# Scheduling pass over the decoder step: layer-norm statistics folding, warm-up matmuls after each norm, earlier PSUM bank release, unrolled FFN pair loop, reordered weight splitting

A Trainium2 kernel in raw Bass, reviewed for correctness before it was run.

## The reference

~~~python
import jax, jax.numpy as jnp
from jax import lax
import numpy as np
D_MODEL = 1024
BATCH = 1
SEQ = 256
DEPTH = 2
DEC_BATCH = 8
DEC_SEQ = 4
PAST_LEN = 2048
PAGE_SIZE = 128
N_MEM = 256
D_CONV = D_MODEL // 2
CONV_K = 3
LRU_WIDTH = D_MODEL // 2
LRU_BLOCKS = 8
LRU_BLOCK = LRU_WIDTH // LRU_BLOCKS
LRU_CONV_K = 4
LRU_C = 8.0
ATT_HEADS = 4
ATT_HEAD_DIM = 128
ATT_WIDTH = ATT_HEADS * ATT_HEAD_DIM
N_BRANCH = 3
D_FF = 2816
IN_SPLITS = [D_CONV, D_CONV, D_CONV, LRU_WIDTH, LRU_WIDTH, ATT_WIDTH, N_BRANCH * D_MODEL]
IN_COLS = sum(IN_SPLITS)
IN_OFFSETS = [int(v) for v in np.cumsum(IN_SPLITS)[:-1]]
DN_ALPHA = (2.0 * DEPTH) ** 0.25
DN_BETA = (8.0 * DEPTH) ** -0.25
LN_EPS = 1e-5
kernel_name = "hybrid_conv_rglru_memattn_decoder_step"
def _layernorm(x, g, b):
    xf = x.astype(jnp.float32)
    mu = jnp.mean(xf, axis=-1, keepdims=True)
    var = jnp.mean(jnp.square(xf - mu), axis=-1, keepdims=True)
    y = (xf - mu) * lax.rsqrt(var + LN_EPS) * g.astype(jnp.float32) + b.astype(jnp.float32)
    return y.astype(x.dtype)
def _swiglu(x, wg, wu, wd):
    return (jax.nn.silu(x @ wg) * (x @ wu)) @ wd
def _causal_dwconv(u, buf, w):
    k = w.shape[0]
    t = u.shape[1]
    ext = jnp.concatenate([buf.astype(u.dtype), u], axis=1)
    y = ext[:, 0:t] * w[0]
    for j in range(1, k):
        y = y + ext[:, j:j + t] * w[j]
    return y, ext[:, t:]
def _block_diag(x, w):
    xs = x.reshape(x.shape[:-1] + (LRU_BLOCKS, LRU_BLOCK))
    return jnp.einsum('btnk,nkj->btnj', xs, w).reshape(x.shape)
def _lin_combine(c1, c2):
    a1, b1 = c1
    a2, b2 = c2
    return a1 * a2, a2 * b1 + b2
def _rg_lru(xc, h0, wa, ba, wx, bx, lam):
    r = jax.nn.sigmoid((_block_diag(xc, wa) + ba).astype(jnp.float32))
    i = jax.nn.sigmoid((_block_diag(xc, wx) + bx).astype(jnp.float32))
    log_a = -LRU_C * r * jax.nn.softplus(-lam.astype(jnp.float32))
    a = jnp.exp(log_a)
    b = jnp.sqrt(-jnp.expm1(2.0 * log_a)) * (i * xc.astype(jnp.float32))
    a_cum, b_cum = lax.associative_scan(_lin_combine, (a, b), axis=1)
    h = a_cum * h0.astype(jnp.float32)[:, None, :] + b_cum
    return h.astype(xc.dtype), h[:, -1].astype(h0.dtype)
def _mixer(x, k_mem, v_mem, conv_buf, lru_buf, h0, w_in, conv_w, conv_out,
           lru_conv_w, lru_conv_b, lru_wa, lru_ba, lru_wx, lru_bx, lru_lambda,
           lru_out, att_out, w_o):
    bsz, t, _ = x.shape
    z = x @ w_in
    cv, cb, cc, lx, lg, q, gl = jnp.split(z, IN_OFFSETS, axis=-1)
    u, new_conv = _causal_dwconv(cc * cv, conv_buf, conv_w)
    y_conv = (cb * u) @ conv_out
    xc, new_lru_buf = _causal_dwconv(lx, lru_buf, lru_conv_w)
    xc = xc + lru_conv_b
    h, h_last = _rg_lru(xc, h0, lru_wa, lru_ba, lru_wx, lru_bx, lru_lambda)
    y_lru = (h * jax.nn.gelu(lg)) @ lru_out
    qh = q.reshape(bsz, t, ATT_HEADS, ATT_HEAD_DIM)
    s = jnp.einsum('bthd,bmhd->bhtm', qh, k_mem).astype(jnp.float32) * (ATT_HEAD_DIM ** -0.5)
    p = jax.nn.softmax(s, axis=-1).astype(x.dtype)
    o = jnp.einsum('bhtm,bmhd->bthd', p, v_mem).reshape(bsz, t, ATT_WIDTH)
    y_att = o @ att_out
    g = jax.nn.sigmoid(gl).reshape(bsz, t, N_BRANCH, D_MODEL)
    merged = g[:, :, 0] * y_conv + g[:, :, 1] * y_lru + g[:, :, 2] * y_att
    return merged @ w_o, new_conv, new_lru_buf, h_last
def _layer(x, k_mem, v_mem, conv_buf, lru_buf, h0, W):
    (ln1_g, ln1_b, ln2_g, ln2_b, ln3_g, ln3_b,
     ffn1_wg, ffn1_wu, ffn1_wd, ffn2_wg, ffn2_wu, ffn2_wd,
     w_in, conv_w, conv_out, lru_conv_w, lru_conv_b, lru_wa, lru_ba, lru_wx, lru_bx,
     lru_lambda, lru_out, att_out, w_o) = W
    x = _layernorm(DN_ALPHA * x + 0.5 * _swiglu(x, ffn1_wg, ffn1_wu, ffn1_wd), ln1_g, ln1_b)
    m, new_conv, new_lru_buf, h_last = _mixer(
        x, k_mem, v_mem, conv_buf, lru_buf, h0, w_in, conv_w, conv_out,
        lru_conv_w, lru_conv_b, lru_wa, lru_ba, lru_wx, lru_bx, lru_lambda,
        lru_out, att_out, w_o)
    x = _layernorm(DN_ALPHA * x + m, ln2_g, ln2_b)
    x = _layernorm(DN_ALPHA * x + 0.5 * _swiglu(x, ffn2_wg, ffn2_wu, ffn2_wd), ln3_g, ln3_b)
    return x, new_conv, new_lru_buf, h_last
def setup_inputs(seed: int = 0) -> dict:
    key = jax.random.key(seed)
    ks = jax.random.split(key, 40)
    f32 = jnp.float32
    nrm = lambda k, shape, s: jax.random.normal(k, shape, f32) * s
    d = DEPTH
    u = jax.random.uniform(ks[0], (d, LRU_WIDTH), f32, 0.9, 0.999)
    a0 = u ** (1.0 / LRU_C)
    lru_lambda = jnp.log(a0) - jnp.log1p(-a0)
    return {
        "x_prompt": nrm(ks[1], (BATCH, SEQ, D_MODEL), 1.0),
        "x_sample": nrm(ks[2], (DEC_BATCH, DEC_SEQ, D_MODEL), 1.0),
        "cache_mem_k": nrm(ks[3], (d, DEC_BATCH, N_MEM, ATT_HEADS, ATT_HEAD_DIM), 1.0),
        "cache_mem_v": nrm(ks[4], (d, DEC_BATCH, N_MEM, ATT_HEADS, ATT_HEAD_DIM), DN_BETA),
        "state_conv": nrm(ks[5], (d, DEC_BATCH, CONV_K - 1, D_CONV), 1.0),
        "state_lru_conv": nrm(ks[6], (d, DEC_BATCH, LRU_CONV_K - 1, LRU_WIDTH), 1.0),
        "state_lru_h": nrm(ks[7], (d, DEC_BATCH, LRU_WIDTH), 0.5),
        "mem_prompt": nrm(ks[8], (BATCH, N_MEM, D_MODEL), 1.0),
        "ln1_g": 1.0 + nrm(ks[9], (d, D_MODEL), 0.02),
        "ln1_b": nrm(ks[10], (d, D_MODEL), 0.02),
        "ln2_g": 1.0 + nrm(ks[11], (d, D_MODEL), 0.02),
        "ln2_b": nrm(ks[12], (d, D_MODEL), 0.02),
        "ln3_g": 1.0 + nrm(ks[13], (d, D_MODEL), 0.02),
        "ln3_b": nrm(ks[14], (d, D_MODEL), 0.02),
        "ffn1_wg": nrm(ks[15], (d, D_MODEL, D_FF), D_MODEL ** -0.5),
        "ffn1_wu": nrm(ks[16], (d, D_MODEL, D_FF), D_MODEL ** -0.5),
        "ffn1_wd": nrm(ks[17], (d, D_FF, D_MODEL), DN_BETA * D_FF ** -0.5),
        "ffn2_wg": nrm(ks[18], (d, D_MODEL, D_FF), D_MODEL ** -0.5),
        "ffn2_wu": nrm(ks[19], (d, D_MODEL, D_FF), D_MODEL ** -0.5),
        "ffn2_wd": nrm(ks[20], (d, D_FF, D_MODEL), DN_BETA * D_FF ** -0.5),
        "w_in": nrm(ks[21], (d, D_MODEL, IN_COLS), D_MODEL ** -0.5),
        "conv_w": nrm(ks[22], (d, CONV_K, D_CONV), CONV_K ** -0.5),
        "conv_out": nrm(ks[23], (d, D_CONV, D_MODEL), DN_BETA * D_CONV ** -0.5),
        "lru_conv_w": nrm(ks[24], (d, LRU_CONV_K, LRU_WIDTH), LRU_CONV_K ** -0.5),
        "lru_conv_b": nrm(ks[25], (d, LRU_WIDTH), 0.02),
        "lru_wa": nrm(ks[26], (d, LRU_BLOCKS, LRU_BLOCK, LRU_BLOCK), LRU_BLOCK ** -0.5),
        "lru_ba": nrm(ks[27], (d, LRU_WIDTH), 0.02),
        "lru_wx": nrm(ks[28], (d, LRU_BLOCKS, LRU_BLOCK, LRU_BLOCK), LRU_BLOCK ** -0.5),
        "lru_bx": nrm(ks[29], (d, LRU_WIDTH), 0.02),
        "lru_lambda": lru_lambda,
        "lru_out": nrm(ks[30], (d, LRU_WIDTH, D_MODEL), DN_BETA * LRU_WIDTH ** -0.5),
        "w_k_mem": nrm(ks[31], (d, D_MODEL, ATT_WIDTH), D_MODEL ** -0.5),
        "w_v_mem": nrm(ks[32], (d, D_MODEL, ATT_WIDTH), DN_BETA * D_MODEL ** -0.5),
        "att_out": nrm(ks[33], (d, ATT_WIDTH, D_MODEL), DN_BETA * ATT_WIDTH ** -0.5),
        "w_o": nrm(ks[34], (d, D_MODEL, D_MODEL), DN_BETA * D_MODEL ** -0.5),
    }
def reference(x_prompt, x_sample, cache_mem_k, cache_mem_v, state_conv, state_lru_conv,
              state_lru_h, mem_prompt, ln1_g, ln1_b, ln2_g, ln2_b, ln3_g, ln3_b,
              ffn1_wg, ffn1_wu, ffn1_wd, ffn2_wg, ffn2_wu, ffn2_wd, w_in, conv_w,
              conv_out, lru_conv_w, lru_conv_b, lru_wa, lru_ba, lru_wx, lru_bx,
              lru_lambda, lru_out, w_k_mem, w_v_mem, att_out, w_o):
    dt = x_prompt.dtype
    bp = x_prompt.shape[0]
    weights = (ln1_g, ln1_b, ln2_g, ln2_b, ln3_g, ln3_b,
               ffn1_wg, ffn1_wu, ffn1_wd, ffn2_wg, ffn2_wu, ffn2_wd,
               w_in, conv_w, conv_out, lru_conv_w, lru_conv_b, lru_wa, lru_ba, lru_wx, lru_bx,
               lru_lambda, lru_out, att_out, w_o)
    xp = x_prompt
    xs = x_sample
    p_k, p_v, p_conv, p_lconv, p_h = [], [], [], [], []
    s_conv, s_lconv, s_h = [], [], []
    for l in range(DEPTH):
        W = tuple(w[l] for w in weights)
        k_mem = (mem_prompt @ w_k_mem[l]).reshape(bp, N_MEM, ATT_HEADS, ATT_HEAD_DIM)
        v_mem = (mem_prompt @ w_v_mem[l]).reshape(bp, N_MEM, ATT_HEADS, ATT_HEAD_DIM)
        conv0 = jnp.zeros((bp, CONV_K - 1, D_CONV), dt)
        lconv0 = jnp.zeros((bp, LRU_CONV_K - 1, LRU_WIDTH), dt)
        h0 = jnp.zeros((bp, LRU_WIDTH), dt)
        xp, nc, nl, nh = _layer(xp, k_mem, v_mem, conv0, lconv0, h0, W)
        p_k.append(k_mem)
        p_v.append(v_mem)
        p_conv.append(nc)
        p_lconv.append(nl)
        p_h.append(nh)
        xs, sc, sl, sh = _layer(xs, cache_mem_k[l], cache_mem_v[l], state_conv[l],
                                state_lru_conv[l], state_lru_h[l], W)
        s_conv.append(sc)
        s_lconv.append(sl)
        s_h.append(sh)
    return (xp, xs,
            jnp.stack(p_k), jnp.stack(p_v), jnp.stack(p_conv), jnp.stack(p_lconv), jnp.stack(p_h),
            jnp.stack(s_conv), jnp.stack(s_lconv), jnp.stack(s_h))
_drawn_inputs = setup_inputs
def setup_inputs(seed=0):
    import zlib
    import numpy as np
    out = dict(_drawn_inputs(seed))
    spreads = {}
    factors = {'cache_mem_k': 8.0, 'cache_mem_v': 8.0, 'lru_ba': 8.0, 'lru_bx': 7.072, 'att_out': 3.443}
    for name, (base, spread) in spreads.items():
        noise = np.random.default_rng([zlib.crc32(name.encode()), seed]).standard_normal(out[name].shape)
        drawn = base * np.exp(spread * noise) if base else spread * noise
        out[name] = __import__('jax').numpy.asarray(drawn.astype(out[name].dtype))
    for name, factor in factors.items():
        out[name] = (out[name] * factor).astype(out[name].dtype)
    return out
~~~

## The kernel before

This version passed the check below.

Parts that the change does not touch are left out, as marked.

~~~python
from contextlib import ExitStack
import concourse.bass as bass
from concourse import mybir
F32 = mybir.dt.float32
F32R = mybir.dt.float32r
ALU = mybir.AluOpType
ACT = mybir.ActivationFunctionType
AX_X = mybir.AxisListType.X
P = 128
HEAD = 128
BC = 256
GELU_C = 0.7978845608028654
GELU_A = 0.044715
ATANH_TERMS = 9
IDENT, CONSTS = 2, 7
ACT_STEPS, DVE_STEPS = 1, 82
def halves(K):
    cut = 4 if K > 4 else 2
    return ((0, cut), (cut, K))
class Order:
    def __init__(self, eng, sem, base):
        self.eng, self.sem, self.base, self.k = eng, sem, base, 0
    def did(self, ins):
        ins.then_inc(self.sem, 1)
# ... lines 25 to 30 left out
def hybrid_decoder_step(nc, I, O):
    L, D, FF = I["ffn1_wg"].shape
    TP = I["x_prompt"].shape[1]
    NS, TS, _ = I["x_sample"].shape
    T = TP + NS * TS
    M = I["mem_prompt"].shape[1]
    CK, DC = I["conv_w"].shape[1:]
    LK, LW = I["lru_conv_w"].shape[1:]
    AH = I["cache_mem_k"].shape[3]
    KD = D // P
    KB = DC // P
    KF = FF // P
    NT = TP // P
    MT = M // P
    assert LW == DC == AH * HEAD and TP == M == BC and KF % 2 == 0 and KD == 8 and KB == 4
    ALPHA = (2.0 * L) ** 0.25
    EPS = 1e-5
    SCALE = HEAD ** -0.5
    CG, LG_ = CK - 1 + TS, LK - 1 + TS
    CX, LX = CK - 1 + TP + NS * CG, LK - 1 + TP + NS * LG_
    CO, LO = CX - (CK - 1), LX - (LK - 1)
    CS, LS = TP + CK - 1, TP + LK - 1
    DK = (8, 8, KF - 16)
    PRE = L * 4
    PAIRS_F, PAIRS_D = KF // 2, KD // 2
    OFF_F1 = 0
    OFF_D1 = OFF_F1 + 2 * PAIRS_F
    OFF_Z = OFF_D1 + 3 * PAIRS_D
    NZ = 6 * KB // 2
    OFF_B = OFF_Z + NZ
    OFF_O = OFF_B + 3 * 2 * PAIRS_D
    OFF_F2 = OFF_O + PAIRS_D
    OFF_D2 = OFF_F2 + 2 * PAIRS_F
    NB = OFF_D2 + 3 * PAIRS_D
# ... lines 65 to 70 left out
    NPR = r
    NSC, NSL = NS * (CK - 1), NS * (LK - 1)
    NST = NSC + NSL + NS
    C_PC, C_PL, C_PH = 0, CK - 1, CK - 1 + LK - 1
    C_SC = C_PH + 1
    C_SL = C_SC + NSC
    C_SH = C_SL + NSL
    NCOL = C_SH + NS
    with ExitStack() as ctx:
        def sb(name, shape, dt=F32):
            return ctx.enter_context(nc.sbuf_tensor(name, shape, dt))
        def sem(name):
            return ctx.enter_context(nc.semaphore(name))
# ... lines 84 to 107 left out
        POOL_WORDS = 2 * KB * LX + 2 * KB * T + KB * T * 2 + KB * CX + 2 * KB * LX + 2 * T
# ... lines 109 to 168 left out
        ps = ctx.enter_context(nc.psum_tensor("ps", [P, 8, 512], F32))
# ... lines 170 to 206 left out
        def rows(w, l):
            return w[l].rearrange("(k p) n -> p k n", p=P)
        def samples(v, start, width, lo, hi):
            return v[:, :, start:start + NS * width].rearrange("p k (b w) -> p k b w", w=width)[:, :, :, lo:hi]
        def tokens(v):
            return v[:, :, TP:T].rearrange("p k (b w) -> p k b w", w=TS)
        @block.sync
        def _(sp):
# ... lines 215 to 217 left out
            for h in range(2):
                c = slice(h * D // 2, (h + 1) * D // 2)
                sp.dma_start(ms[:, :, c], I["mem_prompt"][0].rearrange("(t p) d -> p t d", p=P)[:, :, c]).then_inc(mem_in[h], 16)
            sp.dma_start(raw[:, 0, :, :], rows(I["w_k_mem"], 0)[:, :, 0:BC]).then_inc(raw_full[0], 16)
            sp.dma_start(raw[:, 1, :, :], rows(I["w_k_mem"], 0)[:, :, BC:2 * BC]).then_inc(raw_full[1], 16)
            sp.dma_start(xs[:, :, :], I["x_prompt"][0].rearrange("(t p) d -> p t d", p=P)).then_inc(x_in, 16)
            sp.dma_start(xss[:, :], I["x_sample"].rearrange("b t d -> (b t) d")).then_inc(x_in, 16)
# ... lines 225 to 322 left out
        def _(pe):
            mm = nc.tensor.matmul
            for s in (ktp, so_psum):
                pe.sem_inc(s, 2)
            def stream(n, s, K, operand, bank, start=True, stop=True, ready=None):
                for h, (k0, k1) in enumerate(halves(K)):
                    pe.wait_ge(lo_ready, 2 * n + h + 1)
# ... lines 330 to 341 left out
            def x_tiles(k):
                return xh[:, k, :], xl[:, k, :]
            def h_tiles(first):
                return lambda k: (hh[:, first + k, :], hl[:, first + k, :])
            pe.wait_ge(consts, IDENT)
            for k in range(KD):
# ... lines 348 to 352 left out
                if k % 2:
                    i.then_inc(mem_psum, 1)
            def x_transposes(k0):
                pe.wait_ge(x_in, 32)
                for k in range(k0, k0 + 4):
# ... lines 358 to 391 left out
            with pe.Fori(0, L) as l:
# ... lines 393 to 400 left out
                i.then_inc(st_psum, 1)
                def ffn(f, off_f, off_d, ln):
                    xr = l * (3 * KD) + KD * (1 + (0 if f == 0 else 2))
                    def pair(i, ready=None):
                        n = n0 + off_f + 2 * i
                        for s in range(2):
                            pe.wait_ge(drained, n + s - 1)
                            stream(n + s, s, KD, x_tiles, 2 * s, ready=ready if s == 0 else None)
                    pair(0, lambda k: pe.wait_ge(x_ready, xr - KD + k + 1))
                    with pe.Fori(1, PAIRS_F) as i:
                        pair(i)
                    for b in range(3 * PAIRS_D):
                        j, c = divmod(b, 3)
                        n = n0 + off_d + b
                        if c == 0:
                            pe.wait_ge(drained, n0 + off_d + (-1, 0, 3, 6)[j])
                        pe.wait_ge(h_ready, l * (2 * PAIRS_F) + f * PAIRS_F + (8 * c + DK[c]) // 2)
                        if b < 3 * PAIRS_D - 1:
                            stream(n, b % 2, DK[c], h_tiles(8 * c), 2 * (j % 2), start=c == 0, stop=c == 2)
                        else:
                            last_block(n, b % 2, DK[c], h_tiles(8 * c), 2 * (j % 2), False, ln)
                def last_block(n, s, K, operand, bank, start, ln, ready=None):
                    def stat(kind, tile, first=False, last=False):
                        return mm(ps[:, 4 + kind, 0:T], ones[:, :], tile, start=first, stop=last)
                    cut = halves(K)[0][1]
                    for t in range(2):
                        for k in range(K):
                            if t == 0 and k in (0, cut):
                                pe.wait_ge(lo_ready, 2 * n + (k > 0) + 1)
                            if t == 0 and ready is not None:
                                ready(k)
                            if t == 1 and k == K - 1:
                                pe.wait_ge(y_tail, l * 3 + ln + 1)
                                stat(0, y[:, KD - 2, :])
                                pe.wait_ge(sq_ready, l * 15 + 5 * ln + 4)
                                stat(1, sq[:, 0, :])
                            mh, ml = operand(k)
                            out = ps[:, bank + t, 0:T]
                            wh = whi[:, s, k, t * P:(t + 1) * P]
                            wl = wlo[:, s, k, t * P:(t + 1) * P]
                            mm(out, wh, mh, start=start and k == 0, stop=False)
                            mm(out, wh, ml, start=False, stop=False)
                            i = mm(out, wl, mh, start=False, stop=k == K - 1)
                            if t == 1 and k in (cut - 1, K - 1):
                                i.then_inc(pe_half, 1)
                        if t == 0:
                            i.then_inc(tile_done, 1)
                            for kind in range(2):
                                pe.wait_ge(summed, l * 18 + 6 * ln + 5 + kind)
                                stat(kind, sums[:, kind, 0, :], first=True)
                    pe.wait_ge(drained, n + 1)
                    stat(0, y[:, KD - 1, :], last=True).then_inc(stats_psum, 1)
                    pe.wait_ge(sq_ready, l * 15 + 5 * ln + 5)
                    stat(1, sq[:, 1, :], last=True).then_inc(stats_psum, 1)
                ffn(0, OFF_F1, OFF_D1, 0)
                def z_pair(i, ready=None):
                    for s in range(2):
                        n = n0 + OFF_Z + 2 * i + s
                        pe.wait_ge(drained, n - 1)
                        stream(n, s, KD, x_tiles, 2 * s, ready=ready if s == 0 else None)
                def lru_gates(r):
                    pe.wait_ge(xc_ready, l * KB + 2 * r + 2)
                    pe.wait_ge(bd_in, (l + 1) * 64)
                    if r:
                        pe.wait_ge(bd_tanh, l * 8 + 4)
                    for k in range(2):
                        for j in range(2):
                            mm(ps[:, 4 + 2 * k + j, 0:LO], bd[:, j, 2 * r + k, :], xc[:, 2 * r + k, 0:LO],
                               start=True, stop=True).then_inc(bd_psum, 1)
                z_pair(0, lambda k: pe.wait_ge(x_ready, l * (3 * KD) + KD + k + 1))
                with pe.Fori(1, NZ // 2 - 1) as i:
# ... lines 472 to 480 left out
                    pe.wait_ge(kv_in[e], l * (16 * NS) + 16 * i + 16)
                    for h in range(AH):
                        for t in range(MT):
                            r = nc.tensor.transpose(ps[:, 4 + h // 2, (h % 2) * M + t * P:(h % 2) * M + (t + 1) * P],
                                                    kv[:, e, t, h * HEAD:(h + 1) * HEAD], ident[:, :])
                    r.then_inc(ktp, 1)
                def sample_scores(i, e):
                    pe.wait_ge(kts_ready, l * NS + 2 * i + e + 1)
                    pe.wait_ge(drained, n0 + OFF_B)
                    for h in range(AH):
                        for t in range(MT):
                            r = mm(ps[:, 6, bass.ds(i * (2 * AH * TS) + (t * P + e * AH * TS + h * TS), TS)],
                                   kts[:, h, t * P:(t + 1) * P], q[:, h, bass.ds(i * (2 * TS) + (TP + e * TS), TS)],
                                   start=True, stop=True)
                    r.then_inc(ss_psum, 1)
                def branch(b, i, early, middle, late):
                    n = n0 + OFF_B + 8 * b + 2 * i
                    early()
                    pe.wait_ge(gate_tanh, l * (3 * PAIRS_D) + (b * PAIRS_D + 1) + i)
                    stream(n, 0, KD, x_tiles, 0)
                    middle()
                    pe.wait_ge(drained, n)
                    pe.wait_ge((conv_done, b_ready, c_ready)[b], (l + 1) * (1, 1, AH + 1)[b] + (b == 2))
                    stream(n + 1, 1, KB, h_tiles(KB * b), 2)
                    late()
                pe.wait_ge(drained, n0 + OFF_B - 1)
                pe.wait_ge(bd_tanh, l * 8 + 8)
                pe.sem_inc(pe_past, 1)
                with pe.Fori(0, PAIRS_D) as i:
                    branch(0, i, lambda: k_transposes(i, 0),
                           lambda: (sample_scores(i, 0), k_transposes(i, 1)),
                           lambda: sample_scores(i, 1))
                pe.wait_ge(sst_ready, l + 1)
                for t in range(MT):
                    r = nc.tensor.transpose(ps[:, 7, t * P:(t + 1) * P], sst[:, t, :], ident[:, :])
                r.then_inc(ssp_psum, 1)
                def prompt_scores(i):
                    pe.wait_ge(qs_ready, l * AH + i + 1)
                    for t in range(NT):
                        r = mm(ps[:, 4, t * M:(t + 1) * M], qs[:, t * P:(t + 1) * P],
                               kt[:, bass.ds(l, 1), bass.ds(i, 1), :].rearrange("p a b m -> p (a b m)"), start=True, stop=True)
                    r.then_inc(sc_psum, 1)
                def prompt_transposes(i):
# ... lines 524 to 535 left out
                def sample_values(i, e):
# ... lines 537 to 543 left out
                    r.then_inc(so_psum, 1)
                def branch_b(i, first):
                    def middle():
                        if first:
# ... lines 548 to 562 left out
                branch_b(0, True)
                with pe.Fori(1, PAIRS_D) as i:
                    branch_b(i, False)
                pe.wait_ge(col_ready, l + 1)
                pe.sem_inc(pe_past, 1)
                for k in range(KB):
                    r = nc.tensor.transpose(ps[0:NCOL, 4, k * P:(k + 1) * P], col[:, k, :], ident[:, :])
                r.then_inc(col_psum, 1)
                with pe.Fori(0, PAIRS_D) as i:
                    branch(2, i, lambda: None, lambda: None, lambda: None)
                pe.wait_ge(gate_tanh, (l + 1) * (3 * PAIRS_D) + 1)
                pe.wait_ge(rows_ready, l + 1)
                for j in range(PAIRS_D):
                    n = n0 + OFF_O + j
                    pe.wait_ge(drained, n - 1)
                    if j == 0:
                        stream(n, 0, KD, h_tiles(3 * KB), 0,
                               ready=lambda k: pe.wait_ge(m_ready, l * PAIRS_D + k // 2 + 2) if k % 2 == 0 else None)
                    elif j < PAIRS_D - 1:
                        stream(n, j % 2, KD, h_tiles(3 * KB), 2 * (j % 2))
                    else:
                        last_block(n, j % 2, KD, h_tiles(3 * KB), 2 * (j % 2), True, 1)
                ffn(1, OFF_F2, OFF_D2, 2)
            pe.wait_ge(drained, PRE + L * NB)
            for t in range(NT + 1):
                w = P if t < NT else NS * TS
                for k in range(KD):
                    pe.wait_ge(x_full, 4 + L * 3 * KD - KD + k + 1)
# ... lines 591 to 594 left out
        def _(act):
            s_ = nc.scalar
            act.sem_inc(gate_tanh, 1)
            def hi(n, s, K, h, grows=False):
                k0, k1 = halves(K)[h]
                if h == 0:
                    act.wait_ge(raw_full[s], 8 * (n - s) + 16)
                act.wait_ge(pe_half, 2 * n - 3 + max(h, grows))
                s_.copy(whi[:, s, k0:k1, :], raw[:, s, k0:k1, :]).then_inc(hi_ready, 1)
            def hi_first(n):
                act.wait_ge(raw_full[n], 16)
                for k0, k1 in halves(KD):
                    s_.copy(whi[:, n, k0:k1, :], raw[:, n, k0:k1, :]).then_inc(hi_ready, 1)
            hi_first(0)
            for b in range(KD // 2):
                act.wait_ge(mem_psum, b + 1)
                s_.copy(memh[:, 2 * b:2 * b + 2, :], ps[:, b, 0:2 * M].rearrange("p (k m) -> p k m", k=2)).then_inc(mem_hi, 1)
            hi_first(1)
            for n in range(PRE):
                for h in range(2):
                    hi(n + 2, n % 2, KD, h)
                for b in (2 * n, 2 * n + 1) if n < 2 else ():
                    act.wait_ge(x_psum, b + 1)
                    s_.copy(x[:, 2 * b:2 * b + 2, :], ps[:, 4 + 2 * (b % 2):6 + 2 * (b % 2), 0:T]).then_inc(x_full, 1)
                if n % 4 == 2:
                    l = n // 4
                    act.wait_ge(kt_psum, l + 1)
                    s_.copy(kt[:, l, :, :].rearrange("p h m -> p (h m)"),
                            ps[:, 4 + 2 * l:6 + 2 * l, :].rearrange("p b m -> p (b m)")).then_inc(kt_ready, 1)
            with act.Fori(0, L) as l:
# ... lines 625 to 634 left out
                def ffn(f, off_f, off_d, ln):
                    with act.Fori(0, PAIRS_F) as i:
# ... lines 637 to 643 left out
                        act.wait_ge(drained, n + 2)
                        s_.copy(hh[:, bass.ds(i * 2, 2), :], hf[:, :, :]).then_inc(ffn_hi, 1)
                    load_ln()
                    for b in range(3 * PAIRS_D):
# ... lines 648 to 658 left out
                def squares(n, j, ln):
                    act.wait_ge(drained, n + 1)
                    out = sums[:, 1] if j == 0 else sq[:, :, :]
                    s_.activation(out, y[:, 2 * j:2 * j + 2, :], ACT.Square).then_inc(sq_ready, 1)
                def norm(n, s, K, ln):
                    act.wait_ge(y_tail, l * 3 + ln + 1)
                    s_.activation(sq[:, 0, :], y[:, KD - 2, :], ACT.Square).then_inc(sq_ready, 1)
                    hi(n + 2, s, K, 0)
                    act.wait_ge(drained, n + 1)
                    s_.activation(sq[:, 1, :], y[:, KD - 1, :], ACT.Square).then_inc(sq_ready, 1)
                    act.wait_ge(stats_psum, l * 6 + 2 * ln + 1)
                    s_.activation(msq[:, :], ps[:, 4, 0:T], ACT.Square).then_inc(msq_ready, 1)
                    s_.copy(mean[:, :], ps[:, 4, 0:T]).then_inc(mean_ready, 1)
                    act.wait_ge(var_ready, l * 6 + 2 * ln + 2)
                    s_.activation(lnv[:, :], var[:, :], ACT.Ln, bias=eps[:, ln:ln + 1]).then_inc(rstd_ready, 1)
                    act.wait_ge(rstd_ready, l * 6 + 2 * ln + 1)
                    s_.activation(rstd[:, :], lnv[:, :], ACT.Exp, scale=-0.5).then_inc(rstd_ready, 1)
                    gc, bc = ROWS[f"ln{ln + 1}_g"], ROWS[f"ln{ln + 1}_b"]
                    for k in range(KD):
                        if k % 2 == 0:
                            act.wait_ge(normed, l * (3 * PAIRS_D) + PAIRS_D * ln + k // 2 + 1)
                        affine = dict(bias=pt[:, bc + k:bc + k + 1], scale=pt[:, gc + k:gc + k + 1])
                        s_.activation(x[:, k, :], y[:, k, :], ACT.Identity, **affine).then_inc(x_full, 1)
                        if k % 2 == 0:
                            s_.activation(xh[:, k, :], y[:, k, :], ACT.Identity, **affine).then_inc(xh_even, 1)
                        if k == 3:
                            hi(n + 2, s, K, 1)
                ffn(0, OFF_F1, OFF_D1, 0)
                def z_hi(j, K=KD):
                    for h in range(2):
                        hi(n0 + OFF_Z + j + 2, j % 2, K, h)
                for j in range(8):
                    z_hi(j)
                act.wait_ge(a_full, l + 1)
                s_.copy(hh[:, 0:KB, :], cv[:, :, :]).then_inc(a_hi, 1)
                z_hi(8)
                z_hi(9)
                act.wait_ge(drained, n0 + OFF_Z + 10)
                s_.activation(g1[:, :, :], lgb[:, :, :], ACT.Square).then_inc(g_sq, 1)
                def lru_tanh(r):
                    for k in range(2):
                        for j, t in enumerate((t1, t2)):
                            act.wait_ge(bd_psum, l * 8 + 4 * r + 2 * k + j + 1)
                            s_.activation(t[:, 2 * r + k, 0:LO], ps[:, 4 + 2 * k + j, 0:LO], ACT.Tanh, scale=0.5,
                                          bias=der[:, j, 2 * r + k:2 * r + k + 1]).then_inc(bd_tanh, 1)
                z_hi(10)
                lru_tanh(0)
                act.wait_ge(g_in, l + 1)
                s_.activation(g1[:, :, :], g1[:, :, :], ACT.Tanh, scale=GELU_C).then_inc(g_tanh, 1)
                z_hi(11, KB)
                lru_tanh(1)
                act.wait_ge(bd_tanh, l * 8 + 8)
                for k in range(KB):
                    s_.activation(t1[:, k, 0:LO], t1[:, k, 0:LO], ACT.Tanh, scale=der[:, 2, k:k + 1],
                                  bias=der[:, 2, k:k + 1]).then_inc(lru_t, 1)
                def k_copy(i, e):
                    act.wait_ge(ktp, l * NS + 2 * i + (e + 3))
                    s_.copy(kts[:, :, :].rearrange("p h m -> p (h m)"),
                            ps[:, 4:6, :].rearrange("p b m -> p (b m)")).then_inc(kts_ready, 1)
                def gates(b, i, n):
                    act.wait_ge(pe_half, 2 * n + 2)
# ... lines 720 to 738 left out
                act.wait_ge(b_full, l + 1)
                s_.activation(hh[:, KB:2 * KB, :], lgb[:, :, :], ACT.Copy, scale=0.5).then_inc(b_hi, 1)
                def stage(i):
                    s_.copy(qs[:, :], q[:, bass.ds(i, 1), 0:TP].rearrange("p a t -> p (a t)"))
                    s_.copy(vs[:, :, :], vt[:, bass.ds(l, 1), :, bass.ds(i * HEAD, HEAD)].rearrange(
                        "p a m d -> p (a m) d")).then_inc(qs_ready, 1)
                def branch_b(i, first):
                    n = n0 + OFF_B + 8 + 2 * i
                    stage(i)
# ... lines 748 to 760 left out
                    act.wait_ge(pv_psum, l * AH + i + 1)
                    s_.copy(hh[:, bass.ds(i + 2 * KB, 1), 0:TP].rearrange("p a t -> p (a t)"), ps[:, 7, 0:TP]).then_inc(c_hi, 1)
                branch_b(0, True)
                with act.Fori(1, PAIRS_D) as i:
                    branch_b(i, False)
                act.wait_ge(so_psum, (l + 1) * NS + 2)
                s_.copy(hh[:, 2 * KB:3 * KB, TP:T], ps[:, 6, 0:AH * NS * TS].rearrange("p (h t) -> p h t", h=AH)).then_inc(c_hi, 1)
                act.wait_ge(col_psum, l + 1)
                act.wait_ge(rows_left, l + 1)
                s_.copy(rows_out[:, :], ps[0:NCOL, 4, :]).then_inc(rows_ready, 1)
                def branch_c(i, K):
# ... lines 772 to 778 left out
                    act.wait_ge(m_full, l * PAIRS_D + i + 2)
                    s_.copy(hh[:, bass.ds(i * 2 + 3 * KB, 2), :], y[:, bass.ds(i * 2, 2), :]).then_inc(m_hi, 1)
                    if K > KB:
                        hi(n + 3, 1, K, 1)
# ... lines 783 to 801 left out
        def _(dve):
            v = nc.vector
            sub, add, mult = ALU.subtract, ALU.add, ALU.mult
            for s in (c_ready, m_ready, m_full, dve_attn):
                dve.sem_inc(s, 1)
            def lo(n, s, K, h):
                k0, k1 = halves(K)[h]
                dve.wait_ge(hi_ready, 2 * n + h + 1)
                v.tensor_tensor(wlo[:, s, k0:k1, :], raw[:, s, k0:k1, :], whi[:, s, k0:k1, :].bitcast(F32),
                                sub).then_inc(lo_ready, 1)
            def rest(out, full, high):
                return v.tensor_tensor(out, full, high.bitcast(F32), sub)
            for h in range(2):
                lo(0, 0, KD, h)
            for b in range(KD // 2):
                dve.wait_ge(mem_hi, b + 1)
                rest(meml[:, 2 * b:2 * b + 2, :], ps[:, b, 0:2 * M].rearrange("p (k m) -> p k m", k=2),
                     memh[:, 2 * b:2 * b + 2, :]).then_inc(mem_lo, 1)
            for h in range(2):
                lo(1, 1, KD, h)
            for n in range(PRE):
                for h in range(2):
                    lo(n + 2, n % 2, KD, h)
                dve.wait_ge(pe_half, 2 * n + 2)
                l, c, s = n // 4, n % 4, n % 2
                dst = kn[:, l] if c < 2 else vt[:, l]
                v.tensor_copy(dst[:, :, s * BC:(s + 1) * BC], ps[:, 2 * s:2 * s + 2, 0:BC]).then_inc(drained, 1)
                if n < KD // 2:
                    dve.wait_ge(x_full, n + 1)
# ... lines 831 to 833 left out
            with dve.Fori(0, L) as l:
# ... lines 835 to 861 left out
                def ffn(f, off_f, off_d, ln):
                    with dve.Fori(0, PAIRS_F) as i:
                        n = n0 + off_f + 2 * i
                        lo(n + 2, 0, KD, 0)
                        dve.wait_ge(ffn_tanh, l * (2 * PAIRS_F) + f * PAIRS_F + i + 1)
                        v.scalar_tensor_tensor(sg[:, :, :], th[:, :, :], 1.0, ps[:, 0:2, 0:T], add, mult).then_inc(drained, 1)
                        lo(n + 2, 0, KD, 1)
                        lo(n + 3, 1, KD, 0)
# ... lines 870 to 872 left out
                        lo(n + 3, 1, KD, 1)
                        dve.wait_ge(ffn_hi, l * (2 * PAIRS_F) + f * PAIRS_F + i + 1)
                        rest(hl[:, bass.ds(i * 2, 2), :], hf[:, :, :], hh[:, bass.ds(i * 2, 2), :]).then_inc(h_ready, 1)
                    for b in range(3 * PAIRS_D):
                        j, c = divmod(b, 3)
                        n = n0 + off_d + b
                        K = DK[(c + 2) % 3] if b < 3 * PAIRS_D - 2 else KD
                        if b == 3 * PAIRS_D - 1:
                            norm(n, b % 2, K, 4 * ALPHA, 3, ln)
                        elif c == 2:
                            residual(n, j, 4 * ALPHA, 3)
                            lo(n + 2, b % 2, K, 0)
                            sum_pair(n, j, ln)
                            lo(n + 2, b % 2, K, 1)
                        else:
                            lo(n + 2, b % 2, K, 0)
                            lo(n + 2, b % 2, K, 1)
                def residual(n, j, scale, blocks):
                    dve.wait_ge(pe_half, 2 * n + 2)
                    bank = 2 * (j % 2)
                    v.scalar_tensor_tensor(y[:, 2 * j:2 * j + 2, :], x[:, 2 * j:2 * j + 2, :], scale,
                                           ps[:, bank:bank + 2, 0:T], mult, add).then_inc(drained, blocks)
                def sum_pair(n, j, ln):
                    done, squared = l * 18 + 6 * ln, l * 15 + 5 * ln
                    if j == 0:
                        return
                    dve.wait_ge(drained, n + 1)
                    if j == 2:
                        dve.wait_ge(summed, done + 1)
                    v.tensor_tensor(sums[:, 0], y[:, 0:2, :] if j == 1 else sums[:, 0], y[:, 2 * j:2 * j + 2, :],
                                    add).then_inc(summed, 1)
                    dve.wait_ge(sq_ready, squared + j + 1)
                    if j == 2:
                        dve.wait_ge(summed, done + 2)
                    v.tensor_tensor(sums[:, 1], sums[:, 1], sq[:, :, :], add).then_inc(summed, 1)
                    if j == 2:
                        for kind in range(2):
                            dve.wait_ge(summed, done + 3 + kind)
                            v.tensor_tensor(sums[:, kind, 0], sums[:, kind, 0], sums[:, kind, 1], add).then_inc(summed, 1)
                def norm(n, s, K, scale, blocks, ln):
                    bank = 2 * ((PAIRS_D - 1) % 2)
                    dve.wait_ge(tile_done, l * 3 + ln + 1)
                    v.scalar_tensor_tensor(y[:, KD - 2, :], x[:, KD - 2, :], scale, ps[:, bank, 0:T],
                                           mult, add).then_inc(y_tail, 1)
                    dve.wait_ge(pe_half, 2 * n + 2)
                    v.scalar_tensor_tensor(y[:, KD - 1, :], x[:, KD - 1, :], scale, ps[:, bank + 1, 0:T],
                                           mult, add).then_inc(drained, blocks)
                    lo(n + 2, s, K, 0)
                    dve.wait_ge(stats_psum, l * 6 + 2 * ln + 2)
                    dve.wait_ge(msq_ready, l * 3 + ln + 1)
                    v.tensor_tensor(var[:, :], ps[:, 5, 0:T], msq[:, :], sub).then_inc(var_ready, 1)
                    dve.wait_ge(var_ready, l * 6 + 2 * ln + 1)
                    v.tensor_scalar(var[:, :], var[:, :], 0.0, None, ALU.max).then_inc(var_ready, 1)
                    dve.wait_ge(mean_ready, l * 3 + ln + 1)
                    for k in range(0, KD, 2):
                        v.tensor_tensor(y[:, k:k + 2, :], y[:, k:k + 2, :],
                                        mean[:, :].unsqueeze(1).to_broadcast([P, 2, T]), sub).then_inc(centred, 1)
                    dve.wait_ge(rstd_ready, l * 6 + 2 * ln + 2)
                    def scaled(p):
                        dve.wait_ge(centred, l * (3 * PAIRS_D) + PAIRS_D * ln + p + 1)
                        v.tensor_tensor(y[:, 2 * p:2 * p + 2, :], y[:, 2 * p:2 * p + 2, :],
                                        rstd[:, :].unsqueeze(1).to_broadcast([P, 2, T]), mult).then_inc(normed, 1)
                    scaled(0)
                    for p in range(PAIRS_D):
                        if p < PAIRS_D - 1:
                            scaled(p + 1)
                        at, k = l * (3 * PAIRS_D) + PAIRS_D * ln + p + 1, 2 * p
                        dve.wait_ge(xh_even, at)
                        rest(xl[:, k, :], x[:, k, :], xh[:, k, :]).then_inc(x_ready, 1)
                        dve.wait_ge(x_full, l * (3 * KD) + (4 + KD * ln + k + 2))
                        v.tensor_copy(xh[:, k + 1, :], x[:, k + 1, :]).then_inc(x_hi, 1)
                        dve.wait_ge(x_hi, 4 + at)
                        rest(xl[:, k + 1, :], x[:, k + 1, :], xh[:, k + 1, :]).then_inc(x_ready, 1)
                        if p == 1:
                            lo(n + 2, s, K, 1)
                ffn(0, OFF_F1, OFF_D1, 0)
                dve.wait_ge(st_psum, l + 1)
                st = ps[:, 7, 0:KB * NST].rearrange("p (k r) -> p k r", k=KB)
                od.did(v.memset(cve[:, :, 0:CK - 1], 0.0))
                od.did(v.tensor_copy(samples(cve, CS, CG, 0, CK - 1),
                                     st[:, :, 0:NSC].rearrange("p k (b r) -> p k b r", b=NS)))
                od.did(v.memset(lxe[:, :, 0:LK - 1], 0.0))
                od.did(v.tensor_copy(samples(lxe, LS, LG_, 0, LK - 1),
                                     st[:, :, NSC:NSC + NSL].rearrange("p k (b r) -> p k b r", b=NS)))
                od.did(v.tensor_copy(h0[:, :, :], st[:, :, NSC + NSL:NST]))
                def z_block(j, K=KD):
# ... lines 959 to 969 left out
                    elif group == 3:
                        od.did(v.tensor_copy(lxe[:, pair, LK - 1:LS], z[:, :, 0:TP]))
                        v.tensor_copy(samples(lxe[:, pair], LS, LG_, LK - 1, LG_), tokens(z)).then_inc(drained, 1)
                    else:
                        v.tensor_copy((cv, cb, None, None, lgb, q)[group][:, pair, :], z).then_inc(drained, 1)
                    lo(n + 2, s, K, 1)
                dve.wait_ge(k_out, 16 * L)
# ... lines 977 to 1007 left out
                dve.wait_ge(a_full, l + 1)
                rest(hl[:, 0:KB, :], cv[:, :, :], hh[:, 0:KB, :]).then_inc(conv_done, 1)
                for j in range(1, LK):
                    for k in range(KB):
# ... lines 1012 to 1029 left out
                dve.wait_ge(lru_t, l * KB + KB)
                v.tensor_scalar(t3[:, :, 0:LO], t1[:, :, 0:LO], 1.0, None, add).then_inc(lru_d, 1)
                dve.wait_ge(xc_ready, l * KB + KB)
                od.did(v.scalar_tensor_tensor(t2[:, :, 0:LO], t2[:, :, 0:LO], 1.0, xc[:, :, 0:LO], add, mult))
                def branch_y(b, i, K):
# ... lines 1035 to 1040 left out
                    out = y[:, pair, :] if b == 0 else tg[:, :, :]
                    v.scalar_tensor_tensor(out, tg[:, :, :], 1.0, ps[:, 2:4, 0:T], add, mult).then_inc(drained, 2)
                    if K == KB:
                        lo(n + 3, 1, K, 1)
# ... lines 1045 to 1078 left out
                od.did(v.tensor_copy(col[:, :, C_PH:C_SC], t1[:, :, TP - 1:TP]))
                v.tensor_copy(col[:, :, C_SH:NCOL].unsqueeze(3), samples(t1, LS, LG_, TS - 1, TS)).then_inc(col_ready, 1)
                branch_gl(0, 3, 0)
                dve.wait_ge(g_tanh, l + 1)
# ... lines 1083 to 1092 left out
                v.scalar_tensor_tensor(hl[:, KB:2 * KB, :], lgb[:, :, :], 0.5, hh[:, KB:2 * KB, :].bitcast(F32),
                                       mult, sub).then_inc(b_ready, 1)
                def branch_b(i, first):
                    oa = Order(dve, dve_attn, l * (4 * AH) + 4 * i + 1)
                    if first:
# ... lines 1098 to 1126 left out
                    rest(hl[:, bass.ds(i + 2 * KB, 1), 0:TP].rearrange("p a t -> p (a t)"), ps[:, 7, 0:TP],
                         hh[:, bass.ds(i + 2 * KB, 1), 0:TP].rearrange("p a t -> p (a t)")).then_inc(c_ready, 1)
                    assert oa.k == 4
                branch_b(0, True)
# ... lines 1131 to 1133 left out
                rest(hl[:, 2 * KB:3 * KB, TP:T], ps[:, 6, 0:AH * NS * TS].rearrange("p (h t) -> p h t", h=AH),
                     hh[:, 2 * KB:3 * KB, TP:T]).then_inc(c_ready, 1)
                def branch_c(i, K):
                    branch_gl(2, i, 0)
# ... lines 1138 to 1145 left out
                    rest(hl[:, bass.ds(i * 2 + 3 * KB, 2), :], y[:, bass.ds(i * 2, 2), :],
                         hh[:, bass.ds(i * 2 + 3 * KB, 2), :]).then_inc(m_ready, 1)
                    if K > KB:
                        lo(n0 + OFF_O + 1, 1, K, 1)
# ... lines 1150 to 1163 left out
_INS = ["x_prompt", "x_sample", "cache_mem_k", "cache_mem_v", "state_conv", "state_lru_conv", "state_lru_h",
# ... lines 1165 to 1167 left out
def kernel(**inputs):
# ... lines 1169 to 1174 left out
    _, M, _ = inputs["mem_prompt"].shape
    AH, HD = inputs["cache_mem_k"].shape[3:]
# ... lines 1177 to 1182 left out
    for name in _INS:
        a = _np.ascontiguousarray(inputs[name])
        arrays[f"in_{name}"] = a
        I[name] = nc.dram_tensor(f"in_{name}", a.shape, _mybir.dt.from_np(a.dtype), kind="ExternalInput").ap()
    for name, shape in outs:
        O[name] = nc.dram_tensor(f"out_{name}", tuple(shape), _mybir.dt.float32, kind="ExternalOutput").ap()
# ... lines 1189 to 1192 left out
~~~

## The change

The change shortens the stalls around each layer norm and keeps the TensorEngine active through them. The next-to-last output tile and its square are added into the running sums on VectorE, so PE needs fewer statistics matmuls, and a run of dummy matmuls follows the statistics to hold the PE clock up. The norm tail is split more finely so that the first normalised tile reaches ScalarE sooner. Several waits are moved or relaxed (gate banks, output projection, memory-split prologue, one weight half), and the FFN pair loop is unrolled by two.

~~~diff
--- before.py
+++ after.py
@@ -11,8 +11,9 @@
 BC = 256
 GELU_C = 0.7978845608028654
 GELU_A = 0.044715
 ATANH_TERMS = 9
+WARM = 20
 IDENT, CONSTS = 2, 7
 ACT_STEPS, DVE_STEPS = 1, 82
 def halves(K):
     cut = 4 if K > 4 else 2
@@ -406,10 +407,11 @@
                         for s in range(2):
                             pe.wait_ge(drained, n + s - 1)
                             stream(n + s, s, KD, x_tiles, 2 * s, ready=ready if s == 0 else None)
                     pair(0, lambda k: pe.wait_ge(x_ready, xr - KD + k + 1))
-                    with pe.Fori(1, PAIRS_F) as i:
-                        pair(i)
+                    with pe.Fori(0, PAIRS_F // 2) as i:
+                        pair(2 * i + 1)
+                        pair(2 * i + 2)
                     for b in range(3 * PAIRS_D):
                         j, c = divmod(b, 3)
                         n = n0 + off_d + b
                         if c == 0:
@@ -429,12 +431,11 @@
                                 pe.wait_ge(lo_ready, 2 * n + (k > 0) + 1)
                             if t == 0 and ready is not None:
                                 ready(k)
                             if t == 1 and k == K - 1:
-                                pe.wait_ge(y_tail, l * 3 + ln + 1)
-                                stat(0, y[:, KD - 2, :])
-                                pe.wait_ge(sq_ready, l * 15 + 5 * ln + 4)
-                                stat(1, sq[:, 0, :])
+                                for kind in range(2):
+                                    pe.wait_ge(summed, l * 24 + 8 * ln + 7 + kind)
+                                    stat(kind, sums[:, kind, 0, :], first=True)
                             mh, ml = operand(k)
                             out = ps[:, bank + t, 0:T]
                             wh = whi[:, s, k, t * P:(t + 1) * P]
                             wl = wlo[:, s, k, t * P:(t + 1) * P]
@@ -444,15 +445,14 @@
                             if t == 1 and k in (cut - 1, K - 1):
                                 i.then_inc(pe_half, 1)
                         if t == 0:
                             i.then_inc(tile_done, 1)
-                            for kind in range(2):
-                                pe.wait_ge(summed, l * 18 + 6 * ln + 5 + kind)
-                                stat(kind, sums[:, kind, 0, :], first=True)
                     pe.wait_ge(drained, n + 1)
                     stat(0, y[:, KD - 1, :], last=True).then_inc(stats_psum, 1)
                     pe.wait_ge(sq_ready, l * 15 + 5 * ln + 5)
                     stat(1, sq[:, 1, :], last=True).then_inc(stats_psum, 1)
+                    for _ in range(WARM):
+                        mm(ps[:, 7, 0:2 * BC], hh[:, 0, 0:P], hh[:, 0:2, 0:BC], start=True, stop=True)
                 ffn(0, OFF_F1, OFF_D1, 0)
                 def z_pair(i, ready=None):
                     for s in range(2):
                         n = n0 + OFF_Z + 2 * i + s
@@ -486,8 +486,9 @@
                     r.then_inc(ktp, 1)
                 def sample_scores(i, e):
                     pe.wait_ge(kts_ready, l * NS + 2 * i + e + 1)
                     pe.wait_ge(drained, n0 + OFF_B)
+                    pe.wait_ge(bd_tanh, l * 8 + 8)
                     for h in range(AH):
                         for t in range(MT):
                             r = mm(ps[:, 6, bass.ds(i * (2 * AH * TS) + (t * P + e * AH * TS + h * TS), TS)],
                                    kts[:, h, t * P:(t + 1) * P], q[:, h, bass.ds(i * (2 * TS) + (TP + e * TS), TS)],
@@ -503,9 +504,9 @@
                     pe.wait_ge((conv_done, b_ready, c_ready)[b], (l + 1) * (1, 1, AH + 1)[b] + (b == 2))
                     stream(n + 1, 1, KB, h_tiles(KB * b), 2)
                     late()
                 pe.wait_ge(drained, n0 + OFF_B - 1)
-                pe.wait_ge(bd_tanh, l * 8 + 8)
+                pe.wait_ge(bd_tanh, l * 8 + 6)
                 pe.sem_inc(pe_past, 1)
                 with pe.Fori(0, PAIRS_D) as i:
                     branch(0, i, lambda: k_transposes(i, 0),
                            lambda: (sample_scores(i, 0), k_transposes(i, 1)),
@@ -573,9 +574,10 @@
                 pe.wait_ge(gate_tanh, (l + 1) * (3 * PAIRS_D) + 1)
                 pe.wait_ge(rows_ready, l + 1)
                 for j in range(PAIRS_D):
                     n = n0 + OFF_O + j
-                    pe.wait_ge(drained, n - 1)
+                    if j > 0:
+                        pe.wait_ge(drained, n - 1)
                     if j == 0:
                         stream(n, 0, KD, h_tiles(3 * KB), 0,
                                ready=lambda k: pe.wait_ge(m_ready, l * PAIRS_D + k // 2 + 2) if k % 2 == 0 else None)
                     elif j < PAIRS_D - 1:
@@ -604,12 +606,12 @@
             def hi_first(n):
                 act.wait_ge(raw_full[n], 16)
                 for k0, k1 in halves(KD):
                     s_.copy(whi[:, n, k0:k1, :], raw[:, n, k0:k1, :]).then_inc(hi_ready, 1)
-            hi_first(0)
             for b in range(KD // 2):
                 act.wait_ge(mem_psum, b + 1)
                 s_.copy(memh[:, 2 * b:2 * b + 2, :], ps[:, b, 0:2 * M].rearrange("p (k m) -> p k m", k=2)).then_inc(mem_hi, 1)
+            hi_first(0)
             hi_first(1)
             for n in range(PRE):
                 for h in range(2):
                     hi(n + 2, n % 2, KD, h)
@@ -674,10 +676,10 @@
                     act.wait_ge(rstd_ready, l * 6 + 2 * ln + 1)
                     s_.activation(rstd[:, :], lnv[:, :], ACT.Exp, scale=-0.5).then_inc(rstd_ready, 1)
                     gc, bc = ROWS[f"ln{ln + 1}_g"], ROWS[f"ln{ln + 1}_b"]
                     for k in range(KD):
-                        if k % 2 == 0:
-                            act.wait_ge(normed, l * (3 * PAIRS_D) + PAIRS_D * ln + k // 2 + 1)
+                        if k % 2 == 0 or k == 1:
+                            act.wait_ge(normed, l * (3 * (PAIRS_D + 1)) + (PAIRS_D + 1) * ln + (1, 2, 3, 0, 4, 0, 5)[k])
                         affine = dict(bias=pt[:, bc + k:bc + k + 1], scale=pt[:, gc + k:gc + k + 1])
                         s_.activation(x[:, k, :], y[:, k, :], ACT.Identity, **affine).then_inc(x_full, 1)
                         if k % 2 == 0:
                             s_.activation(xh[:, k, :], y[:, k, :], ACT.Identity, **affine).then_inc(xh_even, 1)
@@ -704,10 +706,11 @@
                 z_hi(10)
                 lru_tanh(0)
                 act.wait_ge(g_in, l + 1)
                 s_.activation(g1[:, :, :], g1[:, :, :], ACT.Tanh, scale=GELU_C).then_inc(g_tanh, 1)
-                z_hi(11, KB)
+                hi(n0 + OFF_B + 1, 1, KB, 0)
                 lru_tanh(1)
+                hi(n0 + OFF_B + 1, 1, KB, 1)
                 act.wait_ge(bd_tanh, l * 8 + 8)
                 for k in range(KB):
                     s_.activation(t1[:, k, 0:LO], t1[:, k, 0:LO], ACT.Tanh, scale=der[:, 2, k:k + 1],
                                   bias=der[:, 2, k:k + 1]).then_inc(lru_t, 1)
@@ -810,14 +813,14 @@
                 v.tensor_tensor(wlo[:, s, k0:k1, :], raw[:, s, k0:k1, :], whi[:, s, k0:k1, :].bitcast(F32),
                                 sub).then_inc(lo_ready, 1)
             def rest(out, full, high):
                 return v.tensor_tensor(out, full, high.bitcast(F32), sub)
-            for h in range(2):
-                lo(0, 0, KD, h)
             for b in range(KD // 2):
                 dve.wait_ge(mem_hi, b + 1)
                 rest(meml[:, 2 * b:2 * b + 2, :], ps[:, b, 0:2 * M].rearrange("p (k m) -> p k m", k=2),
                      memh[:, 2 * b:2 * b + 2, :]).then_inc(mem_lo, 1)
+            for h in range(2):
+                lo(0, 0, KD, h)
             for h in range(2):
                 lo(1, 1, KD, h)
             for n in range(PRE):
                 for h in range(2):
@@ -892,9 +895,9 @@
                     bank = 2 * (j % 2)
                     v.scalar_tensor_tensor(y[:, 2 * j:2 * j + 2, :], x[:, 2 * j:2 * j + 2, :], scale,
                                            ps[:, bank:bank + 2, 0:T], mult, add).then_inc(drained, blocks)
                 def sum_pair(n, j, ln):
-                    done, squared = l * 18 + 6 * ln, l * 15 + 5 * ln
+                    done, squared = l * 24 + 8 * ln, l * 15 + 5 * ln
                     if j == 0:
                         return
                     dve.wait_ge(drained, n + 1)
                     if j == 2:
@@ -913,8 +916,15 @@
                     bank = 2 * ((PAIRS_D - 1) % 2)
                     dve.wait_ge(tile_done, l * 3 + ln + 1)
                     v.scalar_tensor_tensor(y[:, KD - 2, :], x[:, KD - 2, :], scale, ps[:, bank, 0:T],
                                            mult, add).then_inc(y_tail, 1)
+                    for kind, tile in enumerate((y[:, KD - 2, :], sq[:, 0, :])):
+                        if kind == 0:
+                            dve.wait_ge(y_tail, l * 3 + ln + 1)
+                        else:
+                            dve.wait_ge(sq_ready, l * 15 + 5 * ln + 4)
+                        dve.wait_ge(summed, l * 24 + 8 * ln + 5 + kind)
+                        v.tensor_tensor(sums[:, kind, 0], sums[:, kind, 0], tile, add).then_inc(summed, 1)
                     dve.wait_ge(pe_half, 2 * n + 2)
                     v.scalar_tensor_tensor(y[:, KD - 1, :], x[:, KD - 1, :], scale, ps[:, bank + 1, 0:T],
                                            mult, add).then_inc(drained, blocks)
                     lo(n + 2, s, K, 0)
@@ -923,27 +933,32 @@
                     v.tensor_tensor(var[:, :], ps[:, 5, 0:T], msq[:, :], sub).then_inc(var_ready, 1)
                     dve.wait_ge(var_ready, l * 6 + 2 * ln + 1)
                     v.tensor_scalar(var[:, :], var[:, :], 0.0, None, ALU.max).then_inc(var_ready, 1)
                     dve.wait_ge(mean_ready, l * 3 + ln + 1)
-                    for k in range(0, KD, 2):
-                        v.tensor_tensor(y[:, k:k + 2, :], y[:, k:k + 2, :],
+                    def centre(p):
+                        v.tensor_tensor(y[:, 2 * p:2 * p + 2, :], y[:, 2 * p:2 * p + 2, :],
                                         mean[:, :].unsqueeze(1).to_broadcast([P, 2, T]), sub).then_inc(centred, 1)
+                    def scaled(k0, k1):
+                        dve.wait_ge(centred, l * (3 * PAIRS_D) + PAIRS_D * ln + k0 // 2 + 1)
+                        v.tensor_tensor(y[:, k0:k1, :], y[:, k0:k1, :],
+                                        rstd[:, :].unsqueeze(1).to_broadcast([P, k1 - k0, T]), mult).then_inc(normed, 1)
+                    for p in range(PAIRS_D - 1):
+                        centre(p)
                     dve.wait_ge(rstd_ready, l * 6 + 2 * ln + 2)
-                    def scaled(p):
-                        dve.wait_ge(centred, l * (3 * PAIRS_D) + PAIRS_D * ln + p + 1)
-                        v.tensor_tensor(y[:, 2 * p:2 * p + 2, :], y[:, 2 * p:2 * p + 2, :],
-                                        rstd[:, :].unsqueeze(1).to_broadcast([P, 2, T]), mult).then_inc(normed, 1)
-                    scaled(0)
+                    scaled(0, 1)
+                    scaled(1, 2)
                     for p in range(PAIRS_D):
                         if p < PAIRS_D - 1:
-                            scaled(p + 1)
+                            scaled(2 * p + 2, 2 * p + 4)
                         at, k = l * (3 * PAIRS_D) + PAIRS_D * ln + p + 1, 2 * p
                         dve.wait_ge(xh_even, at)
                         rest(xl[:, k, :], x[:, k, :], xh[:, k, :]).then_inc(x_ready, 1)
                         dve.wait_ge(x_full, l * (3 * KD) + (4 + KD * ln + k + 2))
                         v.tensor_copy(xh[:, k + 1, :], x[:, k + 1, :]).then_inc(x_hi, 1)
                         dve.wait_ge(x_hi, 4 + at)
                         rest(xl[:, k + 1, :], x[:, k + 1, :], xh[:, k + 1, :]).then_inc(x_ready, 1)
+                        if p == 0:
+                            centre(PAIRS_D - 1)
                         if p == 1:
                             lo(n + 2, s, K, 1)
                 ffn(0, OFF_F1, OFF_D1, 0)
                 dve.wait_ge(st_psum, l + 1)
~~~

## The check

The check is the build for the chip, then a run in the instruction-level simulator with its race detector on. The run must end, and the outputs must be finite and agree with the reference within bounds. The ways it can end:

A. it passes
B. a data race: two accesses to the same memory (SBUF, PSUM or DRAM) that nothing orders, a PSUM bank conflict among them
C. a semaphore race: a wait that different increments can meet, or an increment or clear that is not ordered with a wait and can change what the wait sees
D. deadlock or hang: instructions wait on each other for ever, whether the build finds the cycle, the simulator stops, or the run times out
E. NaN or inf turns up in an output or on the way
F. wrong values: finite, but they differ from the reference by more than the check allows
G. a read of memory that was never written or still holds another tile's data, or an access out of bounds
H. the build refuses the kernel: no space, an operand or instruction that the hardware rules do not allow, or a check of the builder such as low-precision accumulation
I. the chip stops the program with an error

## The review, before the run

**Least trusted: the `WARM` matmuls and PSUM bank 7.**
- `last_block` now ends with 20 × `mm(ps[:, 7, 0:2 * BC], hh[:, 0, 0:P], hh[:, 0:2, 0:BC], start=True, stop=True)`. It runs three times per layer, and none of these matmuls increments a semaphore.
- At the top of each layer, before `ffn(0, ...)`, PE issues the state transposes and `i.then_inc(st_psum, 1)`. Their writes are in left-out lines.
- VectorE consumes that result only after its own `ffn(0, OFF_F1, OFF_D1, 0)`: `dve.wait_ge(st_psum, l + 1)`, then `st = ps[:, 7, 0:KB * NST]`. With NS = 8, NST = 16 + 24 + 8 = 48, so `st` is columns 0–191 of bank 7.
- So the state sits in bank 7 throughout `ffn(0)`. The ln 0 warm-up writes columns 0–511 of that bank before VectorE has copied it into `cve`, `lxe` and `h0`.
- Nothing orders the two sides. `st_psum` was raised long before. The last PE signal VectorE takes in `norm` is `stats_psum` at `l * 6 + 2 * ln + 2`, raised by the matmul just before the warm-up. The next PE signal is `pe_half` of a z block, which VectorE waits for after the `st` copies.
- PE does not wait for those copies either. This is a write against a read of the same PSUM bytes, and a possible same-bank collision. If the warm-up lands first, the copied states are finite products of `hh`.
- At ln 1, bank 7's prompt-value readers are covered by the `c_ready` wait in `branch(2, ...)`. At ln 2, the next writer is PE itself. Only ln 0 is exposed.
- `hh[:, 0:2]` is already written. Its next writers (`a_hi`, the next FFN) wait through later PE blocks.

**Statistics counts: safe.** `summed` rises 2 at j=1, 4 at j=2 and 2 in `norm`: 8 per norm, 24 per layer. VectorE waits for +5 and +6 and raises to +7 and +8, which PE awaits. `sq_ready` +4 comes from ScalarE after `y_tail`, and `tile_done` precedes both. There is no cycle. Reuse of `sums` and `sq` is ordered through the next norm's `drained`.

**Norm tail: safe.** `normed` rises 5 times per norm, and ScalarE's table gives 1, 2, 3, 4, 5 at k = 0, 1, 2, 4, 6 with base `l * 15 + 5 * ln`. `centred` still totals 4. `centre(3)` is issued at p=0, before `scaled(6, 8)` at p=2 waits for it.

**FFN unroll: safe.** KF = 22 and PAIRS_F = 11, so five trips cover pairs 1–10 once each.

**Gate banks: the bank uses check.** `bd_tanh` 5 and 6 of the second group release banks 4 and 5, which `k_transposes` writes. `sample_scores` waits for 8 before bank 6. `pe_past` now rises slightly earlier.

**Output projection j=0: bank reuse looks safe.** Banks 0 and 1 are released by `gate_tanh` at `(l + 1) * (3 * PAIRS_D) + 1`. Operands are gated by `m_ready`. Block j=1 still waits on `drained` before bank 2.

**Prologue and split `hi`: probably safe.** The order of `hi_ready` and `lo_ready` increments is kept, and `OFF_Z + 13` equals `OFF_B + 1`. A deadlock would need VectorE to finish `xc` only after the last z block's second `lo`. The visible order suggests `xc` is computed earlier.

**Build: minor doubt.** The moving operand is [128, 2, 256] against a [128, 512] output. The sizes match and fill exactly one bank.

The Trainium skill's PSUM page says a matmul with the first flag overwrites its output elements, and that access by two engines to one bank and quadrant must be ordered by semaphore. With the race detector on, the unordered pair should be reported before any output comparison.

Chances: A 3%, B 80%, C 1%, D 2%, E 1%, F 8%, G 1%, H 3%, I 1%.

Forecast: B

## The result

The version failed with a data race.

~~~text
PsumBankConflict: PSUM bank conflict (core 0): DVE READ(ps) and the earlier PE WRITE(ps) both use PSUM bank 7, partitions 0-31, and nothing orders them: the earlier instruction is PE instruction #2053 and engine DVE is only synchronized with PE instructions through #2033. Two engines may not access one 2048-byte PSUM bank within the same 32-partition quadrant at the same time, reads included and whether or not their bytes overlap (here partitions 0-127 on PE and 0-127 on DVE): the bank is one single-ported RAM per partition and the hardware does not arbitrate. On trn2 the NEFF runs to completion and NRT reports TRAINIUM_NC_ERROR_TYPE_PSUM_COLLISION (NRT_EXEC_COMPLETED_WITH_ERR, code 1004), a colliding read can return corrupted data and a colliding Activation or DVE write is mostly dropped; measured for every pairing of a PE write, an Activation read or write and a DVE read or write in one block, clean across quadrants and across banks. Order the two with a semaphore wait, or put them on different banks. (neuron-cc's scheduler fences such pairs, in a pass concourse does not run; Tile serializes the accesses to each PSUM bank.)
Prior Instruction I-2376 :  PE Matmult out=[dt.float32@ps_set+3584:[[4096, 128], [1, 512]]] in=[dt.float32r@hh_set:[[6336, 128], [288, 2], [1, 256]], dt.float32r@hh_set:[[6336, 128], [1, 128]]] start_tensor_calc=True stop_tensor_calc=True tile_size=(128, 128) tile_position=(0, 0) 
Current Instruction I-7113 : DVE TensorCopy out=[dt.float32@pool_set+7386:[[11448, 128], [306, 4], [6, 8], [1, 2]]] in=[dt.float32@ps_set+3584:[[4096, 128], [48, 4], [1, 16]]]  update:S[dve_order]++1
~~~

## The repair

A later version passed the same check. Against the failing version:

~~~diff
--- before.py
+++ after.py
@@ -445,19 +445,19 @@
                             if t == 1 and k in (cut - 1, K - 1):
                                 i.then_inc(pe_half, 1)
                         if t == 0:
                             i.then_inc(tile_done, 1)
                     pe.wait_ge(drained, n + 1)
                     stat(0, y[:, KD - 1, :], last=True).then_inc(stats_psum, 1)
                     pe.wait_ge(sq_ready, l * 15 + 5 * ln + 5)
                     stat(1, sq[:, 1, :], last=True).then_inc(stats_psum, 1)
                     for _ in range(WARM):
-                        mm(ps[:, 7, 0:2 * BC], hh[:, 0, 0:P], hh[:, 0:2, 0:BC], start=True, stop=True)
+                        mm(ps[:, 6, 0:2 * BC], hh[:, 0, 0:P], hh[:, 0:2, 0:BC], start=True, stop=True)
                 ffn(0, OFF_F1, OFF_D1, 0)
                 def z_pair(i, ready=None):
                     for s in range(2):
                         n = n0 + OFF_Z + 2 * i + s
                         pe.wait_ge(drained, n - 1)
                         stream(n, s, KD, x_tiles, 2 * s, ready=ready if s == 0 else None)
                 def lru_gates(r):
                     pe.wait_ge(xc_ready, l * KB + 2 * r + 2)
                     pe.wait_ge(bd_in, (l + 1) * 64)
~~~

## Why

**The fault.** The change adds, at the end of `last_block`:

`mm(ps[:, 7, 0:2 * BC], hh[:, 0, 0:P], hh[:, 0:2, 0:BC], start=True, stop=True)`, repeated `WARM` = 20 times.

For `ln` = 0, bank 7 is not free. At the top of each layer PE raises `st_psum`. VectorE takes the transposed states from `st = ps[:, 7, 0:KB * NST]` only after its whole `ffn(0, OFF_F1, OFF_D1, 0)`. NST is 16 + 24 + 8 = 48, so live data fills columns 0–191 of bank 7 during that FFN and its norm. The warm-up writes columns 0–511.

**The message, decoded.**
- Offset 3584 in `ps_set` is 7 × 512, the start of bank 7.
- The PE write has 512 columns and the moving pattern `[288, 2], [1, 256]`. That is `hh[:, 0:2, 0:BC]` with T = 288, so it is a warm-up matmul.
- The VectorE read has pattern `[48, 4], [1, 16]`: four groups of NST, first NSC = 16 columns. Its output has strides 306 = CX and 6 = CG. It is the copy into `samples(cve, CS, CG, 0, CK - 1)`, the first of the three copies from `st`.
- VectorE is synchronized through PE #2033 and the write is #2053. The difference is 20, which is `WARM`. This fits #2033 being `stat(1, sq[:, 1, :], last=True)`, whose `stats_psum` increment VectorE waits for in `norm`, and #2053 being the last warm-up.

**Why nothing orders them.** The warm-up matmuls carry no `then_inc`. `st_psum` was raised before the FFN. VectorE's last direct wait on PE in `norm` is `stats_psum`, just before the warm-up. A path through ScalarE does not help: `hi(n + 2, s, K, 1)` waits for `pe_half` at 2(n + 2) − 3 + 1 = 2n + 2, which the closing block raises before its last statistics, and ScalarE's own `stats_psum` wait in `norm` is at `l * 6 + 2 * ln + 1`, raised by the first of the two closing statistics matmuls, also before the warm-up. In the other direction, PE has no wait for the state copies before the warm-up.

**More than a bank conflict.** The bytes overlap, and `start=True` overwrites. In the simulated run the PE write came earlier than the read, so the state columns had already been overwritten when the run reached that copy, where the tool stopped it.

**The repair.** Its only changed line moves the target to `ps[:, 6, 0:2 * BC]`. At `ln` 0 the state is in bank 7 and the statistics are in banks 4 and 5, and the visible code leaves nothing pending in bank 6. The next visible writer of bank 6 is PE itself, in `lru_gates`. At `ln` 1, the last visible VectorE reader of bank 6 is the `rest` from `ps[:, 6, 0:AH * NS * TS]`. It raises `c_ready`, which PE awaits in `branch(2, ...)`. VectorE and PE then no longer share a bank at the state copy, and the states survive. This is a cure, not a silenced check, and the later version passed.

The rest of the change was kept unaltered, so the statistics folding, `normed` counts, `bd_tanh` split, prologue order and unrolled pair loop did not cause this failure.

**Not settled.** The state transposes are among the left-out lines, so their bank is inferred from the VectorE read. No output comparison is shown for the failing version. Moving the state copies ahead of the norm, or skipping the warm-up at `ln` 0, might also work (not run). Whether the warm-up saves time is not shown.

## On a chip

Yes, it would very likely do harm: PE issues the warm-up straight after the statistics, while VectorE still has the rest of the norm to do before the copies. By the Trainium skill's PSUM page, a matmul with the first flag overwrites its output, so warm-up products that land before the copy replace the sample states, giving wrong results without an error. The same page says that if the PE writes and the VectorE read overlap in time in that bank, the run finishes with a collision error and the read can return wrong data; neither was run on a chip.

## The review in hindsight

The review was right in letter and cause. The deciding step was to ask what bank 7 already held when the warm-up ran: "So the state sits in bank 7 throughout `ffn(0)`." It then compared the last PE signal VectorE takes, `stats_psum`, with the position of the warm-up just after it. The tool's numbers, #2033 against #2053, show that same gap of 20 matmuls. The review also limited the exposure to `ln` 0 and named the copies into `cve`, `lxe` and `h0`; the tool stopped on the `cve` copy.

One real gap is in "Nothing orders the two sides". The review checked only direct waits between VectorE and PE. VectorE also waits on ScalarE through `hi_ready` and `rstd_ready`, and ScalarE waits on PE. The latest PE signal ScalarE takes in `norm` is `stats_psum` at `l * 6 + 2 * ln + 1`; `hi(n + 2, s, K, 1)` needs `pe_half` at 2n + 2, which comes earlier. Both are reached before the warm-up, so the conclusion stands, but the step should have been written out.

## What to carry to other kernels

A matmul whose result is thrown away still writes PSUM. Before choosing its bank, list every bank that holds data not yet read at each place the helper is called, not only at the place it was written for; here three norms share one helper and one of them had a pending operand in bank 7. A semaphore that says the operand is ready keeps the reader from reading too early; it does not hold back a later writer. A new writer on another engine needs an order with the reader's last access, or another bank (or at least another quadrant), whose own readers and writers must then be checked in the same way. When judging order, follow the waits through third engines too.
